# A change to a kernel

A Trainium2 kernel in Tile. Each change is traced through the code before it is run; then its result is given, and at the end why.

## The inputs

From the reference program:

~~~python
D_MODEL = 1024
BATCH = 1
SEQ = 256
DEPTH = 2
GRID_W = 64
CTX_LEN = 256
D_HY = 512
HY_ORDER = 2
HY_SHORT = 3
HY_BANDS = 16
HY_EMB = 1 + 2 * HY_BANDS
HY_HID = 64
HY_COLS = (HY_ORDER + 1) * D_HY
HY_FILT_COLS = HY_ORDER * 2 * D_HY
HY_DECAY_MIN = math.log(1e2) / 1.5
HY_DECAY_MAX = math.log(1e2) / 0.3
D_CF = 512
CF_KERNEL = 31
CF_COLS = 2 * D_CF
D_S5 = 512
S5_GROUP = 16
S5_GROUPS = D_S5 // S5_GROUP
S5_STATE = 64
S5_MAX_RE = -1e-4
N_BRANCH = 3
CF_OFF = HY_COLS
S5_OFF = CF_OFF + CF_COLS
GATE_OFF = S5_OFF + D_S5
IN_COLS = GATE_OFF + N_BRANCH * D_MODEL
D_FF = 2816
N_EXPERTS = 8
TOP_K = 2
D_EXPERT = 3584
N_DENSE = (DEPTH + 1) // 2
N_MOE = DEPTH // 2
ALPHA = (2.0 * DEPTH) ** 0.25
BETA = (8.0 * DEPTH) ** -0.25
LN_EPS = 1e-5
kernel_name = "hybrid_hyena_conformer_s5_moe_dit"
~~~

The reference program's inputs, by name, type and shape:

~~~text
x: float32 [1, 256, 1024]
c: float32 [1, 1024]
ctx: float32 [1, 256, 1024]
c_ctx: float32 [1024]
w_mod: float32 [2, 1024, 6144]
b_mod: float32 [2, 6144]
w_in: float32 [2, 1024, 6144]
hy_short_w: float32 [2, 3, 1536]
hy_short_b: float32 [2, 1536]
hy_f_w1: float32 [2, 33, 64]
hy_f_b1: float32 [2, 64]
hy_f_w2: float32 [2, 64, 64]
hy_f_b2: float32 [2, 64]
hy_f_w3: float32 [2, 64, 2048]
hy_f_b3: float32 [2, 2048]
hy_freq: float32 [2, 2, 64]
hy_decay: float32 [2, 2048]
hy_bias: float32 [2, 2, 512]
w_hy_out: float32 [2, 512, 1024]
cf_dw_w: float32 [2, 31, 512]
cf_dw_b: float32 [2, 512]
cf_ln_g: float32 [2, 512]
cf_ln_b: float32 [2, 512]
w_cf_out: float32 [2, 512, 1024]
s5_a_re: float32 [2, 2, 32, 64]
s5_a_im: float32 [2, 2, 32, 64]
s5_log_dt: float32 [2, 2, 32]
s5_b_re: float32 [2, 2, 32, 64, 16]
s5_b_im: float32 [2, 2, 32, 64, 16]
s5_c_re: float32 [2, 2, 32, 16, 64]
s5_c_im: float32 [2, 2, 32, 16, 64]
s5_d: float32 [2, 512]
s5_w_glu: float32 [2, 512, 512]
s5_b_glu: float32 [2, 512]
w_s5_out: float32 [2, 512, 1024]
w_o: float32 [2, 1024, 1024]
ln1_g: float32 [2, 1024]
ln1_b: float32 [2, 1024]
ln2_g: float32 [2, 1024]
ln2_b: float32 [2, 1024]
ffn_w1: float32 [1, 1024, 2816]
ffn_w3: float32 [1, 1024, 2816]
ffn_w2: float32 [1, 2816, 1024]
moe_router: float32 [1, 1024, 8]
moe_w1: float32 [1, 8, 1024, 3584]
moe_w3: float32 [1, 8, 1024, 3584]
moe_w2: float32 [1, 8, 3584, 1024]
~~~

## The kernel

This version passes the check below. Parts that the changes do not touch are left out, as marked.

~~~python
import itertools
import math
from contextlib import ExitStack, nullcontext
import numpy as np
import concourse.bass as bass
import concourse.tile as tile
from concourse import mybir
FT = mybir.dt.float32
FR = mybir.dt.float32r
I32 = mybir.dt.int32
AF = mybir.ActivationFunctionType
OP = mybir.AluOpType
# ... lines 13 to 17 left out
G = 32
GB = 8
NB = G // GB
# ... lines 21 to 24 left out
NOV = 3
NMS = 5
# ... lines 27 to 38 left out
def tables():
# ... lines 40 to 56 left out
    c["ramp"] = np.broadcast_to(np.arange(64, dtype=f32), (128, 64)).copy()
# ... lines 58 to 63 left out
    c["moec"] = np.broadcast_to(np.concatenate([i8, (i8[None, :] < i8[:, None]).ravel(), CAPS,
                                                np.arange(128)]).astype(f32), (128, 208)).copy()
# ... lines 66 to 68 left out
class Net:
    def __init__(self, tc, ins, out):
# ... lines 71 to 74 left out
        self.es = ExitStack()
    def pool(self, name, bufs=1, **kw):
        return self.tc.tile_pool(name=name, bufs=bufs, **kw)
    def t4(self, shape, name, tag, dt=FT):
        return self.mx.tile(shape, dt, name=name, tag=tag, bufs=self.bufs[tag])
    def t2(self, shape, name, dt=FT):
        return self.mx.tile(shape, dt, name=name, tag="s2", bufs=self.n2)
    def u2(self, shape, name, dt=FT):
        return self.mx.tile(shape, dt, name=name, tag="u2", bufs=self.m2)
    def ps(self, name, tag="mm"):
        return self.psum.tile([128, 512], FT, name=name, tag=tag, bufs=6 if tag == "mm" else 2)
    def quad(self, name, tag, dt=FT):
        t = [self.t4([128, 2, 512], name, tag, dt) for _ in range(2)]
        return [t[j // 2][:, j % 2] for j in range(4)]
    def split(self, h, lo, src, scale=None):
        nc = self.nc
        if scale is None:
            nc.scalar.copy(h, src)
# ... lines 93 to 101 left out
    def wchunk(self, src, n, tags=None):
        nc = self.nc
        r = []
        with nullcontext() if tags else self.tc.high_priority(offset=self.ahead):
# ... lines 106 to 109 left out
            for q in range(2):
                c = slice(q * 512, (q + 1) * 512)
# ... lines 112 to 120 left out
    def exp_exact(self, out, x, n):
        nc = self.nc
        xc = self.u2([128, n], "ex_x")
        nc.vector.tensor_scalar(xc, x, -87.0, 88.0, op0=OP.max, op1=OP.min)
        k = self.u2([128, n], "ex_k")
        nc.vector.tensor_scalar(k, xc, 1.0 / math.log(2.0), MAGIC, op0=OP.mult, op1=OP.add)
        nc.vector.tensor_scalar(k, k, -MAGIC, None, op0=OP.add)
        r = self.u2([128, n], "ex_r")
        nc.vector.scalar_tensor_tensor(r, k, -LN2H, xc, op0=OP.mult, op1=OP.add)
        nc.vector.scalar_tensor_tensor(r, k, -LN2L, r, op0=OP.mult, op1=OP.add)
        p = xc
        nc.vector.tensor_scalar(p, r, 1.0 / 5040.0, None, op0=OP.mult)
        for d in (720.0, 120.0, 24.0, 6.0, 2.0, 1.0):
            nc.vector.scalar_tensor_tensor(p, p, 1.0 / d, r, op0=OP.add, op1=OP.mult)
        nc.vector.tensor_scalar(k, k, 127.0, 8388608.0, op0=OP.add, op1=OP.mult)
        ki = r.bitcast(I32)
        nc.vector.tensor_copy(ki, k)
        nc.vector.scalar_tensor_tensor(out, p, 1.0, r, op0=OP.add, op1=OP.mult)
    def reduce2pi(self, a, n, consts):
        nc = self.nc
        nc.vector.tensor_scalar(n, a, INV2PI, MAGIC, op0=OP.mult, op1=OP.add)
        nc.vector.tensor_scalar(n, n, -MAGIC, None, op0=OP.add)
        for c in consts:
            nc.vector.scalar_tensor_tensor(a, n, -c, a, op0=OP.mult, op1=OP.add)
        nc.vector.tensor_scalar(a, a, -PI, PI, op0=OP.max, op1=OP.min)
    def sincos(self, sn, cs, a):
        nc = self.nc
        nc.scalar.activation(sn, a, AF.Sin)
        nc.scalar.activation(cs, a, AF.Sin, scale=0.5)
        nc.scalar.activation(cs, cs, AF.Square)
        nc.vector.tensor_scalar(cs, cs, -2.0, 1.0, op0=OP.mult, op1=OP.add)
    def s5_scratch(self, l):
        d = self.dram
        return dict(
            we=d.tile([NB, 2, 128, GB * 128], FT, name=f"s5we{l}"),
            wc=d.tile([NB, 2, 128, GB * 128], FT, name=f"s5wc{l}"),
            k=d.tile([NB, GB, 16, 15, 16], FT, name=f"s5kk{l}"),
            tb=d.tile([NB, 128, 2 * GB * 64], FT, name=f"s5tb{l}"),
            mg=d.tile([128, G], FT, name=f"s5mg{l}"),
            u=d.tile([G, 16, 8, 64], FT, name=f"s5u{l}"))
    def s5_pre(self, l):
        nc = self.nc
        tc = "Z" if l == 0 else "XC"
        sc = self.s5sc[l]
        fl = lambda a: a.rearrange("p k g -> p (k g)")
        s = self.u2([128, 16, G], "s5s")
        lr, li, ld, dt, x, ang, n1, den, nr, t1, t2, mg = (s[:, j] for j in range(12))
        ab = s[:, 12:14]
        kept = self.sm.tile([128, 4, G], FT, name="s5k", tag="s5k", bufs=1)
        qr, qi, phi, sd = (kept[:, j] for j in range(4))
        nc.sync.dma_start(s[:, 0:3], self.i["s5a"][l])
        nc.sync.dma_start(sd, self.i["s5d"][l])
        nc.vector.tensor_scalar(lr, lr, -1e-4, None, op0=OP.min)
        self.exp_exact(dt, ld, G)
        nc.vector.tensor_mul(x, lr, dt)
        nc.vector.tensor_mul(ang, li, dt)
        self.reduce2pi(ang, n1, (P1, P2, P3))
        T = [128, 16, G]
        am, ari = (self.t4([128, 2, 16, G], n, tc) for n in ("am", "ari"))
        ae, ma, ar, ai = am[:, 0], am[:, 1], ari[:, 0], ari[:, 1]
        e3 = self.exps[:, :, None].to_broadcast(T)
        nc.vector.tensor_tensor(ma, e3, x[:, None, :].to_broadcast(T), op=OP.mult)
        nc.vector.tensor_tensor(ae, e3, ang[:, None, :].to_broadcast(T), op=OP.mult)
        self.exp_exact(fl(ma), fl(ma), 16 * G)
        nn = self.u2([128, 512], "nn")
        self.reduce2pi(fl(ae), nn, (Q1, Q2))
        self.sincos(fl(ai), fl(ar), fl(ae))
        for h, k8 in ((0, 8), (1, 15)):
            q = slice(64 * h, 64 * h + 64)
            nc.vector.tensor_copy(phi[q], ae[q, k8])
            nc.vector.tensor_copy(mg[q], ma[q, k8])
        nc.sync.dma_start(sc["mg"], mg)
        nc.vector.tensor_mul(fl(ar), fl(ar), fl(ma))
        nc.vector.tensor_mul(fl(ai), fl(ai), fl(ma))
        for h, k1 in ((0, 15), (1, 8)):
            q = slice(64 * h, 64 * h + 64)
# ... lines 197 to 214 left out
        for b in range(NB):
            gs = slice(b * GB, (b + 1) * GB)
            bc = self.u2([128, 4, GB, 16], "bc")
            nc.sync.dma_start(bc, self.i["s5bc"][l, b])
            bb = self.u2([128, 4, GB, 16], "bb")
# ... lines 220 to 230 left out
            cb = [self.u2([128, GB, 48], "cb") for _ in range(2)]
            for r in range(2):
                nc.gpsimd.memset(cb[r], 0.0)
                for d in range(2):
                    h = slice(d * 64, (d + 1) * 64)
# ... lines 236 to 250 left out
            kf = self.u2([128, 2, GB, 16], "kf")
# ... lines 252 to 262 left out
            kt = self.u2([128, 256], "kt")
            nc.scalar.copy(kt, kp)
# ... lines 265 to 267 left out
            nc.scalar.copy(kf, kq.rearrange("p (g d c) -> p d g c", g=GB, d=2))
            kd = self.u2([128, GB, 16], "kd")
            nc.vector.tensor_tensor(kd, sd[:, gs, None].to_broadcast(B),
                                    self.lag0[:, None, :].to_broadcast(B), op=OP.mult)
            nc.vector.tensor_add(kf[:, 0], kf[:, 0], kd)
            for d in range(2):
                for k in range(d, 8):
                    nc.sync.dma_start(sc["k"][b, :, :, 7 * d + k].rearrange("g h c -> h g c"),
                                      kf[k * 16:(k + 1) * 16, d])
            for r in range(2):
                weT = self.t4([128, GB, 128], "weT", "XL")
                for h in range(2):
                    tq = self.ps("tp", "aux")
                    for j in range(4):
                        nc.tensor.transpose(tq[:, j * 128:(j + 1) * 128], wt[r][:, h * 4 + j], self.ident)
                    nc.scalar.copy(weT[:, 4 * h:4 * h + 4].rearrange("p g m -> p (g m)"), tq)
                nc.sync.dma_start(sc["we"][b, r], weT.rearrange("p g m -> p (g m)"))
            yield
            wc = cmul(8, bc[:, 2], bc[:, 3], nci, OP.subtract, nc.gpsimd)
            for r in range(2):
                nc.sync.dma_start(sc["wc"][b, r], wc[r].rearrange("p g m -> p (g m)"))
            yield
            R = [128, GB, 64]
            tr = self.t4([128, 2, GB, 64], "tr", "XL")
            ann = self.t4([128, 2, GB, 64], "ann", tc)
            an, nn = ann[:, 0], ann[:, 1]
            nc.vector.tensor_tensor(an, phi[:, gs, None].to_broadcast(R), self.ramp[:, None, :].to_broadcast(R),
                                    op=OP.mult)
            self.reduce2pi(fl(an), fl(nn), (Q1, Q2))
            self.sincos(fl(tr[:, 1]), fl(tr[:, 0]), fl(an))
            nc.sync.dma_start(sc["tb"][b], tr.rearrange("p r g j -> p (r g j)"))
            yield
    def s5_in(self, l):
        nc = self.nc
        for ct in range(4):
            o = self.in_tile(l, 20 + ct, 0)
            ut = self.u2([128, 8, 64], "ut")
            nc.scalar.copy(ut, o.rearrange("p (j t) -> p t j", t=8))
            nc.sync.dma_start(self.s5sc[l]["u"][8 * ct:8 * ct + 8].rearrange("g c t j -> (g c) t j"), ut)
    def s5_main(self, l, full):
        nc, sm = self.nc, self.sm
        sc = self.s5sc[l]
        mg = sm.tile([128, G], FT, name="mg", tag="mg", bufs=1)
        nc.sync.dma_start(mg, sc["mg"])
        U2 = [self.t4([128, G // 2, 64], "U", "U") for _ in range(2)]
        for t in range(8):
            for h in range(2):
                nc.sync.dma_start(U2[h][t * 16:(t + 1) * 16],
                                  sc["u"][h * 16:(h + 1) * 16, :, t].rearrange("g c j -> c g j"))
        j0 = 0 if full else 32
        nj = 64 - j0
        nq = 128 // nj
        f = lambda a: a.rearrange("p g j -> p (g j)")
        g2 = []
        for b in range(NB):
            gs = slice(b * GB, (b + 1) * GB)
            while len(g2) < (b // 2 + 1 if full else 2):
                g2.append(self.t4([128, 2, 8, 64], "g2", "XL"))
            U = U2[b // 2][:, (b % 2) * GB:(b % 2 + 1) * GB]
            we, wc = [], []
            for r in range(2):
                we.append(self.t4([128, GB, 128], "we", "XL"))
                nc.sync.dma_start(we[r].rearrange("p g m -> p (g m)"), sc["we"][b, r])
            tb = self.t4([128, 2, GB, 64], "tb", "XL")
            nc.sync.dma_start(tb.rearrange("p r g j -> p (r g j)"), sc["tb"][b])
            cs, sn = tb[:, 0], tb[:, 1]
            E = [128, GB, 64]
            ec = self.t4([128, 2, GB, 64], "ec", "XC")
            for r in range(2):
                ep = self.ps("ep", "aux")
                for g in range(GB):
                    nc.tensor.matmul(ep[:, g * 64:(g + 1) * 64], we[r][:, g], U[:, g], start=True, stop=True)
                nc.scalar.copy(ec[0:64, r].rearrange("p g j -> p (g j)"), ep[0:64])
                nc.scalar.copy(ec[64:128, r].rearrange("p g (s j) -> p g s j", s=2),
                               ep[64:128].rearrange("p (g s j) -> p g s j", g=GB, s=2)[:, :, :, ::-1])
            for r in range(2):
                wc.append(self.t4([128, GB, 128], "wc", "XL"))
                nc.sync.dma_start(wc[r].rearrange("p g m -> p (g m)"), sc["wc"][b, r])
            mt = self.t4([128, GB, 128], "mt", "U")
            for t in range(8):
                nc.sync.dma_start(mt[t * 16:(t + 1) * 16],
                                  sc["k"][b].rearrange("g h l c -> h g (l c)")[:, :, t * 16:t * 16 + 128])
            md = self.mx.tile(E, FT, name="md", tag="md5", bufs=1)
            nc.scalar.copy(md, mg[:, gs, None].to_broadcast(E))
            nc.gpsimd.memset(md[:, :, 0:1], 0.0)
            rr = self.t4([128, 2, GB, 64], "rr", "XC")
            for r in range(2):
                t1 = self.u2(E, "t1")
                nc.vector.tensor_tensor(rr[:, r], ec[:, r], cs, op=OP.mult)
                nc.vector.tensor_tensor(t1, ec[:, 1 - r], sn, op=OP.mult)
# ... lines 358 to 361 left out
            sp = self.t4([128, 2, GB, 64], "sp", "XC")
            q = lambda a: a.rearrange("p g (s j) -> p g s j", s=2)
            for r in range(2):
                t1 = self.u2(E, "t1")
                t2 = self.u2(E, "t2")
                for t in (t1, t2):
                    nc.gpsimd.memset(t[:, :, 0:1], 0.0)
                nc.vector.tensor_tensor(t1[:, :, 1:], z[:, r, :, :63], cs[:, :, :63], op=OP.mult)
                nc.vector.tensor_tensor(t2[:, :, 1:], z[:, 1 - r, :, :63], sn[:, :, :63], op=OP.mult)
                nc.vector.tensor_tensor(t1, t1, t2, op=OP.subtract if r == 0 else OP.add)
                nc.scalar.copy(sp[0:64, r], t1[0:64])
                nc.scalar.copy(q(sp[64:128, r])[:, :, :, ::-1], q(t1[64:128]))
            yp = self.ps("yp", "aux")
            n = GB // nq * 16
            e = slice(0, n * 8)
            v = lambda t: t[:, e].rearrange("p (i g c) -> p g i c", i=8, c=16)
            for p in range(GB // nq):
                for s, w in ((U, mt), (sp[:, 0], wc[0]), (sp[:, 1], wc[1])):
                    for q in range(nq):
                        nc.tensor.matmul(v(yp)[q * nj:(q + 1) * nj, p], s[:, p * nq + q, j0:], w[:, p * nq + q],
                                         start=s is U, stop=w is wc[1])
            a = self.u2([128, 512], "ya")
            w = self.u2([128, 512], "yq")
            nc.scalar.activation(w[:, e], yp[:, e], AF.Square)
            nc.vector.scalar_tensor_tensor(w[:, e], w[:, e], 1.0 / 0.044715, yp[:, e], op0=OP.add, op1=OP.mult)
            nc.scalar.activation(w[:, e], w[:, e], AF.Tanh, scale=math.sqrt(2.0 / math.pi) * 0.044715)
            nc.vector.scalar_tensor_tensor(a[:, e], w[:, e], 1.0, yp[:, e], op0=OP.add, op1=OP.mult)
            rows = slice(b * n % 128, b * n % 128 + n)
            for h in range(2):
                o = self.ps("yt", "aux")[rows]
                for i in range(4):
                    nc.tensor.matmul(o[:, i * 128:(i + 1) * 128], a[:, (4 * h + i) * n:(4 * h + i + 1) * n], self.ident,
                                     start=True, stop=True)
                t = slice(4 - 4 * h, 8 - 4 * h)
                for x in range(nq // 2):
                    nc.scalar.copy(g2[b // 2 if full else x][rows, :, t, j0:][:, :, ::-1],
                                   o.rearrange("p (i x q j) -> p x q i j", x=nq // 2, q=2, j=nj)[:, x])
        return [t[:, q] for t in g2 for q in range(2)]
    def s5_glu(self, l, t0, g2):
        nc, sm = self.nc, self.sm
        gb = sm.tile([128, 4], FT, name="gb", tag="gb", bufs=1)
        nc.sync.dma_start(gb, self.i["s5bg"][l])
        nc.vector.tensor_scalar(gb, gb, 0.5, None, op0=OP.mult)
        c0 = t0 // 8
        gH = self.quad("gH", "XL", FR)
        gL = self.quad("gL", "XL", FR)
        so = self.quad("so", "XC")
        nat = lambda a: a.rearrange("p (j t) -> p t j", t=8)[:, :, c0:]
        for j in range(4):
            nc.scalar.copy(nat(gH[j]), g2[j][:, :, c0:])
            nc.vector.tensor_tensor(nat(gL[j]), g2[j][:, :, c0:], nat(gH[j]).bitcast(FT), op=OP.subtract)
        for jp in range(2):
            w = self.wchunk(self.i["s5wg"][l, jp], 8)
            for jj in range(2):
                j = 2 * jp + jj
                o = self.ps("gl")
                for k in range(4):
                    self.mm3(o[:, t0:], w[jj * 4 + k], (gH[k][:, t0:], gL[k][:, t0:]), k == 0, k == 3)
                th = self.t2([128, 512], "gth")
                nc.scalar.activation(th[:, t0:], o[:, t0:], AF.Tanh, scale=0.25, bias=gb[:, j:j + 1])
                nc.vector.scalar_tensor_tensor(nat(so[j]), nat(th), 1.0, g2[j][:, :, c0:], op0=OP.add, op1=OP.mult)
        return so
    def hy_table(self, pool, nm, **kw):
        w = self.stream.tile([128, 2, 512], FT, name="land", tag="land", bufs=self.nland)
        self.nc.sync.dma_start(w, self.i[nm])
        t = [pool.tile([128, 2, 512], FR, name=nm + r, **kw) for r in "hl"]
        self.split(t[0], t[1], w)
        return t
    def hy_filters(self, l):
        nc = self.nc
        zT = self.t2([33, 256], "zT")
        nc.sync.dma_start(zT, self.i["zT"])
        w12 = self.t2([64, 2, 64], "w12")
        nc.sync.dma_start(w12[0:33, 0], self.i["hy_f_w1"][l])
        nc.sync.dma_start(w12[:, 1], self.i["hy_f_w2"][l])
        hc = self.sm.tile([128, 6], FT, name="hc", tag="hc", bufs=1)
# ... lines 438 to 454 left out
        for o in range(2):
# ... lines 456 to 463 left out
            for q in range(2):
                h = self.t4([128, 2, 512], "h", "Y")
                hq.append(h)
                for tt in range(2):
                    win = self.u2([128, 512], "win")
# ... lines 469 to 476 left out
            for r in range(2):
                hh, hl = (self.t4([128, 2, 512], n, "Y", FR) for n in ("hh", "hl"))
                for tt in range(2):
                    hs = self.u2([128, 512], "hs")
                    nc.vector.tensor_tensor(hs, hq[0][:, tt], hq[1][:, tt], op=OP.add if r == 0 else OP.subtract)
                    self.split(hh[:, tt], hl[:, tt], hs)
                for ft in range(2):
                    ko = self.u2([128, 512], "ko")
                    pp = self.ps("kh", "aux")
                    c = slice(r * 256 + ft * 128, r * 256 + ft * 128 + 128)
# ... lines 487 to 491 left out
    def hy_in(self, l, t0, part):
        nc = self.nc
        q = self.quad(f"q{part}", "Q")
# ... lines 495 to 506 left out
    def hy_turn(self, q, s, out):
        nc = self.nc
        for tt in range(2):
# ... lines 510 to 515 left out
            else:
                nc.scalar.copy(out[0][:, tt], tp)
    def hy_conv(self, kk, z, order, sink):
# ... lines 519 to 521 left out
        for ft in range(2):
            zc = self.ps("zc")
            zs = self.ps("zs")
            for r, o in ((0, zc), (1, zs)):
                c = slice(r * 256 + ft * 128, r * 256 + ft * 128 + 128)
# ... lines 527 to 538 left out
        if order == 0:
            for tt in range(2):
                o = self.ps("iv")
                for k in range(4):
                    c = slice(k // 2 * 256 + tt * 128, k // 2 * 256 + tt * 128 + 128)
                    self.mm3(o, [t[:, k % 2, c] for t in self.dfs], y[k], k == 0, k == 3)
                sink(tt, o)
        else:
            for c in range(4):
                o = self.ps("iv")[:, :256]
                cs = slice(c * 128, (c + 1) * 128)
# ... lines 550 to 573 left out
    def hy_second(self, l, z1, x1, seqs):
        k = self.hy_kk(l, 1)
        for s in seqs:
            def sink(c, o, s=s):
                ss = slice(s * 256, (s + 1) * 256)
# ... lines 579 to 581 left out
    def conf_in(self, l, t0):
# ... lines 583 to 588 left out
        for j in range(4):
# ... lines 590 to 594 left out
            ubs.append(ub)
# ... lines 596 to 602 left out
    def conf_conv(self, l, t0, cfp, ubs):
        nc, sm = self.nc, self.sm
        R = (512 - t0) // 64
        dc = self.quad("dc", "Z")
# ... lines 607 to 616 left out
        for j in range(4):
            nc.vector.tensor_sub(dc[j][:, t0:], dc[j][:, t0:], mu[:, t0:])
            sq.append(self.t2([128, 512], "sq"))
# ... lines 620 to 627 left out
        e = slice(nts[0], 4)
# ... lines 629 to 653 left out
    def norm_affine(self, out, x, g, b):
        nc = self.nc
        mv, rs = self.stats(x)
        nc.vector.scalar_tensor_tensor(out, x, mv[:, 0:1], g, op0=OP.subtract, op1=OP.mult)
        nc.vector.scalar_tensor_tensor(out, out, rs[:, 0:1], b, op0=OP.mult, op1=OP.add)
    def ln_rows(self, l, which):
        r = []
        for i in range(2):
            r.append(self.t4([128, 1024], "lnr", "U"))
            self.nc.sync.dma_start(r[i], self.i["lnr"][l, 2 * which + i:2 * which + i + 1].to_broadcast([128, 1024]))
        return r
    def modulate(self, xn, w, sh, sc):
        nc = self.nc
        cs = slice(w * 256, (w + 1) * 256)
        for kp in range(4):
            tp = self.ps("tp")
            f = self.t2([128, 2, 256], "f")
            for j in range(2):
# ... lines 672 to 676 left out
                if k % 2:
                    nc.scalar.activation(f[:, j], t, AF.Identity, scale=sc[:, k, w:w + 1], bias=sh[:, k, w:w + 1])
                    nc.scalar.copy(self.hh[:, k, cs], f[:, j])
                else:
                    nc.scalar.activation(self.hh[:, k, cs], t, AF.Identity, scale=sc[:, k, w:w + 1],
                                         bias=sh[:, k, w:w + 1])
                    nc.vector.tensor_scalar(f[:, j], t, sc[:, k, w:w + 1], sh[:, k, w:w + 1],
# ... lines 684 to 688 left out
    def mods_half(self, l, part, h, fast, tag):
# ... lines 690 to 702 left out
        for c in range(4):
            w = self.t4([128, 1024], "mw", "Z" if fast and tag == "XL" and h == 1 and c > 1 and part == 0 else tag)
# ... lines 705 to 719 left out
        if fast:
            row = self.t2([2, 512], "mrow")
            nc.scalar.copy(row, pp[0:2])
# ... lines 723 to 732 left out
    def row(self, cols, r, tag="aux", bufs=2):
        nc = self.nc
        for h in range(2):
# ... lines 736 to 740 left out
            nc.scalar.copy(r[:, h * 512:(h + 1) * 512], pp)
# ... lines 742 to 746 left out
    def project(self, o, w, t0=0):
        for a in ((0, 256), (256, 512)) if self.parts > 0 and t0 == 0 else ((t0, 512),):
            t = slice(*a)
# ... lines 750 to 757 left out
    def merge(self, l, t0, first, br, src, scale, mm):
        nc = self.nc
        bH = self.quad("bH", "K", FR)
        bL = self.quad("bL", "XC", FR)
        for j in range(4):
            self.split(bH[j][:, t0:], bL[j][:, t0:], src[j][:, t0:], scale=scale)
        for kp in range(4):
            if first:
                mm.append(self.t4([128, 2, 512], "mm", "Y"))
            ths = []
            for jj in range(2):
                ths.append(self.gate(l, t0, br * 8 + 2 * kp + jj))
# ... lines 770 to 781 left out
    def residual(self, xr, nts, grow, acc, cs):
        for nt in nts:
            t = self.t2([128, 512], "pr")
            self.nc.vector.tensor_mul(t, acc[nt], grow[nt // 2][:, cs])
            self.nc.vector.tensor_add(xr[nt][:, cs], xr[nt][:, cs], t)
    def proj_res(self, l, t0, mm, nts, grow, xr):
        mH, mL = [], []
        for kp in range(4):
            a = self.t4([128, 2, 512], "mH", "Z", FR)
            b = self.t4([128, 2, 512], "mL", "XL", FR)
            for j in range(2):
                self.split(a[:, j, t0:], b[:, j, t0:], mm[kp][:, j, t0:], scale=0.5)
                mH.append(a[:, j])
                mL.append(b[:, j])
        acc = {nt: self.ps("acc") for nt in nts}
        def part(nt, c4, w):
            t = slice(nt * 128, (nt + 1) * 128)
            for k2 in range(2):
                k = c4 * 2 + k2
                self.mm3(acc[nt], (mH[k][:, t], mL[k][:, t]), w[k2], k == 0, k == KD - 1)
# ... lines 802 to 805 left out
        self.residual(xr, nts, grow, acc, slice(0, 512))
        tags = (("XC", "XC"), ("XC", "XC"), ("K", "K"), ("XL", "XL"))
        w = [self.wchunk(self.i["w_o"][l, 1, c4], 2, tags[c4]) for c4 in range(4)]
        for nt in nts:
            acc[nt] = self.ps("acc")
            for c4 in range(4):
                part(nt, c4, w[c4])
            self.residual(xr, (nt,), grow, acc, slice(512, 1024))
    def ffn(self, xr, grow):
        nc = self.nc
        for f0, f1, tags in ((0, 4, "ZZ"), (4, 8, "ZZ"), (8, 14, "ZZU"), (14, 22, "ZUZU")):
            gH, gL = [], []
            for f in range(f0, f1):
                if f % 2 == 0:
                    tag = tags[f // 2 - f0 // 2]
                    gH.append(self.t4([128, 2, 512], "fgH", tag, FR))
                    gL.append(self.t4([128, 2, 512], "fgL", tag, FR))
                pr = []
                for w in ("ffn_w1", "ffn_w3"):
# ... lines 825 to 827 left out
                    pr.append(o)
# ... lines 829 to 833 left out
            for h in range(2):
                pa = [self.ps("pa") for _ in range(4)]
                for pi in range(f0 // 2, f1 // 2):
                    w = self.wchunk(self.i["ffn_w2"][pi, h], 2)
                    q = pi - f0 // 2
                    for nt in range(4):
                        t = slice(nt * 128, (nt + 1) * 128)
# ... lines 841 to 844 left out
                self.residual(xr, range(4), grow, pa, slice(h * 512, (h + 1) * 512))
    def pump(self, n=1):
        while n > 0 and self.bg:
            if next(self.bg[0], self) is self:
                self.bg.pop(0)
            else:
                n -= 1
    def both(self, a, bs):
        b = itertools.chain(*bs)
        end = object()
        while True:
            x = next(a, end)
            yield
            for _ in range(2):
                y = next(b, end)
                yield
            if x is end and y is end:
                return
    def run(self, g):
        for _ in g:
            pass
# ... lines 866 to 873 left out
    def route(self, xr):
        nc, sm, c = self.nc, self.sm, self.const
        self.acc = self.big.tile([128, 4, 1024], FT, name="macc", tag="hl", bufs=1)
# ... lines 877 to 879 left out
        for a in range(2):
            h = xn[2 + a]
            self.norm_affine(h, xr[2 + a], scr, shr)
# ... lines 883 to 887 left out
        for k in range(0, KD, 2):
# ... lines 889 to 893 left out
            nc.scalar.copy(hTs[k // 4][:, k % 4:k % 4 + 2], tp.rearrange("p (j t) -> p j t", j=2))
# ... lines 895 to 946 left out
        self.rankp, self.combp = ([c.tile([128, 2, n], FT, name=f"{nm}{n}") for n in (8, NOV)] for nm in ("rkp", "cbp"))
# ... lines 948 to 968 left out
        def rest():
# ... lines 970 to 984 left out
            for j in range(NOV):
# ... lines 986 to 995 left out
            self.ovi = c.tile([128, NOV + 1], I32, name="ovi")
            nc.vector.tensor_copy(self.ovi, od[:, 8:9 + NOV])
        return rest
    def gather(self, pos, b=0):
        nc, p = self.nc, self.ep
        light = b == 1 or 4 <= pos < 8
        oh = p.tile([128, 2, 128], FR, name="oh", tag="oh", bufs=1)
        ohf = p.tile([128, 2, 128], FT, name="ohf", tag="ohf", bufs=1)
        rk = p.tile([128, 2], FT, name="rk", tag="rk", bufs=2)
        nc.vector.tensor_scalar(rk, self.rankp[pos // 8][:, :, pos % 8], -128.0 * b, None, op0=OP.add)
        for a in range(2):
            m = 64 if light else 128
            for c in range(0, 128, m):
                nc.vector.tensor_scalar(ohf[:, a, c:c + m], self.iota[:, :m], rk[:, a:a + 1], None, op0=OP.is_equal)
        nc.scalar.copy(oh, ohf)
        xs = []
        for parts in ((0, 1),) if light else ((0,), (1,)):
            xg = p.tile([128, KD, 128], FR, name=f"xg{parts[0]}", tag="xg", bufs=8)
            m = 128 // len(parts)
            for q in range(2):
                o = self.psum.tile([128, 512], FT, name="xgp", tag="mm", bufs=3)
                for kk in range(4):
                    k = 4 * q + kk
                    for i, r in enumerate(parts):
                        for a in range(2):
                            nc.tensor.matmul(o[:, kk * 128 + i * m:kk * 128 + (i + 1) * m],
                                             self.hm[:, r, a, k * 128:(k + 1) * 128],
                                             oh[:, a, :m], start=a == 0, stop=a == 1)
                nc.scalar.copy(xg[:, 4 * q:4 * q + 4].rearrange("p k s -> p (k s)"), o)
            xs.append(xg)
        tp = self.psum.tile([128, 512], FT, name="otp", tag="tr", bufs=1)
        for a in range(2):
            nc.tensor.transpose(tp[:, a * 128:(a + 1) * 128], ohf[:, a], self.ident)
        ot = p.tile([128, 2, 128], FR, name="ot", tag="ot", bufs=4)
        nc.scalar.copy(ot.rearrange("p a s -> p (a s)"), tp[:, :256])
        return xs, ot
    def mload(self, src):
        nc, p = self.nc, self.ep
        w = p.tile([128, 2048], FT, name="mland", tag="mland", bufs=5)
        nc.sync.dma_start(w, src)
        r = []
        for q in range(2):
# ... lines 1038 to 1040 left out
            r.append((h, lo))
# ... lines 1042 to 1048 left out
    def up(self, nm, e, ch, xgs):
        ps = [self.psum.tile([128, 512], FT, name="mp", tag="mm", bufs=3) for _ in xgs]
        for q in range(2):
            w = self.mload(self.i[nm][e, ch, :, q * 2048:(q + 1) * 2048])
            for b, xg in enumerate(xgs):
                for kk in range(4):
                    k = 4 * q + kk
                    c = slice(kk % 2 * 512, kk % 2 * 512 + 512)
                    self.mmx(ps[b], xg, k, [a[:, c] for a in w[kk // 2]], k == 0, k == KD - 1)
        return ps
    def up1(self, e, ch, xgs):
        pr = []
        for xg, ps in zip(xgs, self.up("moe_w1", e, ch, xgs)):
            pr.append(self.ep.tile([128, 512], FT, name="ms", tag="ms", bufs=NMS))
            if len(xg) == 2:
                self.nc.scalar.activation(pr[-1], ps, AF.Silu)
            else:
                self.nc.scalar.copy(pr[-1], ps)
        return pr
    def up3(self, e, ch, xgs, pr):
        nc, p = self.nc, self.ep
        gs = []
        for xg, pb, ps in zip(xgs, pr, self.up("moe_w3", e, ch, xgs)):
# ... lines 1072 to 1078 left out
            else:
                p3 = p.tile([128, 512], FT, name="ms3", tag="ms", bufs=NMS)
                nc.scalar.copy(p3, ps)
# ... lines 1082 to 1090 left out
            gs.append(g)
        return gs
    def down(self, w, g, q, f, h, y, start, stop):
        c = slice(h * 512, (h + 1) * 512)
        self.mmx(y, g, f, [a[:, c] for a in w[f - 2 * q]], start, stop)
    def back(self, pos, y, ot, first=False):
        nc, p = self.nc, self.ep
        for q in range(2):
            c = slice(q * 512, (q + 1) * 512)
            yt = y[q]
            if pos >= 7:
                yt = p.tile([128, 512], FT, name="yt", tag="ms", bufs=NMS)
                nc.vector.tensor_mul(yt, y[q], self.g2[:, c])
# ... lines 1104 to 1107 left out
            for a in range(2):
# ... lines 1109 to 1112 left out
                d = self.acc[:, a, c]
# ... lines 1114 to 1117 left out
    def residue(self, y0):
        nc = self.nc
        self.g2 = self.ep.tile([128, 1024], FT, name="g2", tag="xg", bufs=8)
        with self.tc.issue_after(self.last):
            self.row(self.mo[1, 5][:, :, 1], self.g2, "mm", 3)
        yield
        for a in range(2):
            nc.sync.dma_start(y0[:, a], self.xm[:, a])
            nc.vector.tensor_mul(self.acc[:, a], self.acc[:, a], self.g2)
            nc.vector.scalar_tensor_tensor(self.acc[:, a], y0[:, a], ALPHA, self.acc[:, a],
# ... lines 1128 to 1130 left out
    def steps(self, todo, then=None):
        left = None
        def down(pos, ch, e, gs, Y, ot):
            if ch == 0:
                Y.extend(self.psum.tile([128, 512], FT, name="y", tag="y", bufs=4) for _ in range(2))
            ws = []
            for q in range(2):
                ws.append(self.mload(self.i["moe_w2"][e, ch, :, q * 2048:(q + 1) * 2048]))
                if pos != 7 or ch < 6:
                    for f in (2 * q, 2 * q + 1):
                        for h in range(2):
                            self.down(ws[q], gs, q, f, h, Y[h], ch == 0 and f == 0, ch == 6 and f == 3)
            if pos == 7 and ch == 6:
                for h in range(2):
                    for f in range(4):
                        self.down(ws[f // 2], gs, f // 2, f, h, Y[h], False, f == 3)
            if ch == 6:
                self.bg.append(self.back(pos, Y, ot, pos == 1))
        for pos, e, g in todo:
            Y = []
            for ch in range(7):
                if ch == 5 and then:
                    then(pos)
                pr = self.up1(e, ch, [g[0]])
                yield
                if left:
                    down(*left)
                    yield
                left = pos, ch, e, self.up3(e, ch, [g[0]], pr)[0], Y, g[1]
                yield
        down(*left)
        self.pump(1000)
        yield
# ... lines 1164 to 1178 left out
                        nc.vector.tensor_copy(t, y)
                    else:
                        nc.vector.tensor_add(t, t, y)
            yield
    def experts(self, rest):
        nc, tc = self.nc, self.tc
        order = (1, 4, 2, 5, 3, 6, 7)
        turns = [21 * i + d for i, ds in ((1, (1, 5, 9, 13, 17)), (3, (1, 5, 9, 13, 17)), (5, (1, 7, 13)), (6, (4,)))
                 for d in ds]
        with self.pool("moe", reuse_waits="tile") as self.ep, self.pool("psumm", space=PSUM) as self.psum:
            load = lambda t, j: nc.sync.value_load(t[0:1, j:j + 1], min_val=0, max_val=7)
            self.fold = self.ep.tile([128, 64], FT, name="fold", tag="fold", bufs=1)
            nc.vector.tensor_add(self.fold, self.ident[:, :64], self.ident[:, 64:])
            g = {1: self.gather(1)}
            rest()
            g0 = []
            y0 = self.acc[:, 2:4]
            first = self.steps0(load(self.odi, 0), g0, y0)
            def then(pos):
                if pos != order[-1]:
                    nxt = order[order.index(pos) + 1]
                    g[nxt] = self.gather(nxt)
            for n, _ in enumerate(self.steps(((pos, load(self.odi, pos), g.pop(pos)) for pos in order), then)):
                self.pump()
                if n < 2:
                    g0.append(self.gather(0, n))
                if n in turns:
                    next(first)
                    if n == turns[-1]:
                        self.bg += [self.back(0, [y0[:, b, :512], y0[:, b, 512:]], g0[b][1]) for b in range(2)]
                        self.bg.append(self.residue(y0))
            self.pump(1000)
            nov = nc.values_load(self.ovi[0:1, NOV:NOV + 1], min_val=0, max_val=NOV)
            with ExitStack() as es:
                for j in range(NOV):
                    es.enter_context(tc.If(nov >= j + 1))
                    self.run(self.steps([(8 + j, load(self.ovi, j), self.gather(8 + j))]))
    def store_x(self, dst, xr, nts):
        for nt in nts:
            self.nc.sync.dma_start(dst[:, nt], xr[nt])
    def load_x(self, src, nts, tag, scale=False):
        xr = {}
        for nt in nts:
            xr[nt] = self.t4([128, 1024], "xr", tag)
            self.nc.sync.dma_start(xr[nt], src[:, nt])
            if scale:
                self.nc.scalar.mul(xr[nt], xr[nt], ALPHA)
        return xr
    def prepare(self, xr, ws, sh, sc, tag=None):
        for w in ws:
            xn = []
            for nt in (2 * w, 2 * w + 1):
                xn.append(self.t4([128, 1024], "xn", tag) if tag else xr[nt])
                self.norm(xn[-1], xr[nt])
            self.modulate(xn, w, sh, sc)
    def mixer(self, l, xin):
        nc = self.nc
        full = l == 0
        nts = (0, 1, 2, 3) if full else (2, 3)
        ws = (0, 1) if full else (1,)
        t0 = 0 if full else 256
        self.hsw = self.sm.tile([128, 12, 4], FT, name="hsw", tag="hsw", bufs=1)
        nc.sync.dma_start(self.hsw, self.i["hysw"][l])
        self.s5_in(l)
        self.pump(1000)
        v = self.hy_in(l, t0, 2)
        x0 = self.hy_in(l, t0, 0)
        g2 = self.s5_main(l, full)
        z1 = self.hy_first(l, v, x0, ws)
        x1 = self.hy_in(l, t0, 1)
        ho = self.hy_second(l, z1, x1, ws)
        cf = self.conf_in(l, t0)
        mm = []
        so = self.s5_glu(l, t0, g2)
        self.rate = 0
        if full:
            self.bg = [self.mods(0, p, "XL", fast=p == 2) for p in range(2, 6)]
            self.rate = 3
        self.merge(l, t0, True, 2, so, 0.25, mm)
        self.merge(l, t0, False, 0, ho, None, mm)
        co = self.conf_conv(l, t0, *cf)
        self.merge(l, t0, False, 1, co, None, mm)
        self.pump(1000)
        xr = self.load_x(xin, nts, "Q", True)
        grow = {w: self.row(self.mo[l, 2][:, :, w], self.t4([128, 1024], "g1r", "U")) for w in ws}
        gb = self.ln_rows(l, 0)
        self.proj_res(l, t0, mm, nts, grow, xr)
        return xr, gb
    def body(self, dbg=None):
        nc, tc = self.nc, self.tc
        e = self.es.enter_context
        dbg = dbg or {}
        self.ahead, self.nland, self.nwh = 200, 4, 3
        self.n2, self.m2 = 4, 4
        self.bufs = dict(XL=6, XC=4, Q=4, Z=5, Y=4, K=2, U=4)
        self.const = e(self.pool("const"))
        self.dram = e(self.pool("dram", space=DRAM))
        self.md = e(self.pool("md"))
        self.sm = e(self.pool("sm"))
        self.big = e(self.pool("big"))
        mixing = ExitStack()
        self.psum = mixing.enter_context(self.pool("psum", space=PSUM))
        self.dftp = mixing.enter_context(self.pool("dftp"))
        self.stream = mixing.enter_context(self.pool("stream"))
        self.mx = mixing.enter_context(self.pool("mx"))
        c = self.const
        self.mo, self.bg, self.rate = {}, [], 0
        self.parts = 0
        self.s5sc = [self.s5_scratch(l) for l in range(2)]
        self.kd = [self.dram.tile([2, 2, 128, 2, 512], FT, name=f"kd{l}") for l in range(2)]
        xs = self.dram.tile([128, 4, 1024], FT, name="xs")
        self.xm = self.dram.tile([128, 2, 1024], FT, name="xm")
        self.hh = self.big.tile([128, KD, 512], FR, name="hh", tag="hh", bufs=1)
        self.hl = self.big.tile([128, KD, 512], FR, name="hl", tag="hl", bufs=1)
        self.sv = c.tile([128, KD, 2], FT, name="sv")
        with tc.high_priority():
            nc.sync.dma_start(self.sv, self.i["cv"])
            nc.scalar.activation(self.sv, self.sv, AF.Silu)
        self.mhalf = c.tile([128, 4], FT, name="mhalf")
        nc.vector.memset(self.mhalf, -0.5)
        self.ones512 = c.tile([128, 128], FT, name="ones512")
        nc.vector.memset(self.ones512, 1.0 / 512.0)
        self.one = c.tile([128, 1], FT, name="one")
        nc.vector.memset(self.one, 1.0)
        self.ident = c.tile([128, 128], FT, name="ident")
        nc.sync.dma_start(self.ident, self.i["ident"])
        self.exps = c.tile([128, 16], FT, name="exps")
        nc.sync.dma_start(self.exps, self.i["exps"])
        self.lag0 = c.tile([128, 16], FT, name="lag0")
        nc.sync.dma_start(self.lag0, self.i["lag0"])
        self.ramp = c.tile([128, 64], FT, name="ramp")
        nc.sync.dma_start(self.ramp, self.i["ramp"])
        al = (0, 1, 2, 3)
        with tc.high_priority():
            m = [self.mods_half(0, p // 2, p % 2, True, t)
                 for p, t in enumerate(("XL", "XL", "Y", "XC"))]
            for _ in range(3):
                next(m[0], None)
            xr = self.load_x(self.i["xin"], al, "Q")
            for g in m:
                self.run(g)
            self.prepare(xr, (0, 1), self.mo[0, 0], self.mo[0, 1])
        self.bg = [self.s5_pre(0), self.hy_filters(0)]
        self.pump(1000)
        self.dfs = self.hy_table(self.dftp, "dfs")
        xr, gb = self.mixer(0, self.i["xin"])
        self.parts = 4
        for w in (0, 1):
            for nt in (2 * w, 2 * w + 1):
                self.norm_affine(xr[nt], xr[nt], *gb)
            self.prepare(xr, (w,), self.mo[0, 3], self.mo[0, 4], "Y")
        if "x0a" in dbg:
            self.store_x(dbg["x0a"], xr, al)
        for nt in al:
            nc.scalar.mul(xr[nt], xr[nt], ALPHA)
        grow = {w: self.row(self.mo[0, 5][:, :, w], self.t4([128, 1024], "g2r", "K")) for w in (0, 1)}
        self.bg += [self.hy_filters(1), self.both(self.s5_pre(1), [self.mods(1, p) for p in range(6)])]
        self.rate = 3
        self.ffn(xr, grow)
        self.pump(1000)
        gb = self.ln_rows(0, 1)
        self.parts = 4
        for w in (0, 1):
            for nt in (2 * w, 2 * w + 1):
                self.norm_affine(xr[nt], xr[nt], *gb)
            if w:
                self.store_x(xs, xr, (2, 3))
            self.prepare(xr, (w,), self.mo[1, 0], self.mo[1, 1])
        if dbg.get("stop") != 0:
            xr, gb = self.mixer(1, xs)
            for nt in (2, 3):
                self.norm_affine(xr[nt], xr[nt], *gb)
            if "x1a" in dbg:
                self.store_x(dbg["x1a"], xr, (2, 3))
            rest = self.route(xr)
        mixing.close()
        if dbg.get("stop") is None:
            self.experts(rest)
            for a in range(2):
                self.norm_affine(self.acc[:, a], self.acc[:, a], self.acc[:, 2], self.acc[:, 3])
                nc.sync.dma_start(self.out[0, a * 128:(a + 1) * 128], self.acc[:, a])
        self.es.close()
def pack(inputs):
    f32 = np.float32
    I = {k: np.asarray(v) for k, v in inputs.items()}
    L = 2
    C = np.ascontiguousarray
    p = tables()
    tok = np.concatenate([I["ctx"][0], I["x"][0]], 0)
    p["xin"] = C(tok.reshape(4, 128, 1024).transpose(1, 0, 2))
    p["cv"] = C(np.stack([I["c_ctx"], I["c"][0]], -1).reshape(8, 128, 2).transpose(1, 0, 2))
    def cols(w):
        lead, kk, nn = w.shape[:-2], w.shape[-2] // 128, w.shape[-1] // 128
        a = w.reshape(lead + (kk, 128, nn, 128))
        o = len(lead)
        a = a.transpose(tuple(range(o)) + (o + 2, o + 1, o, o + 3))
        return C(a.reshape(lead + (nn, 128, kk * 128)))
    def pairs(w):
        a = cols(w)
        return C(a.reshape(L, a.shape[1] // 2, 2, 128, -1).transpose(0, 1, 3, 2, 4)
                 .reshape(L, a.shape[1] // 2, 128, -1))
    p["w_mod"] = C(I["w_mod"].reshape(L, 4, 2, 128, 12, 512).transpose(0, 4, 1, 3, 2, 5).reshape(L, 12, 4, 128, 1024))
    p["b_mod"] = C(I["b_mod"].reshape(L, 6, 8, 128).transpose(0, 1, 3, 2))
    p["w_in"] = cols(I["w_in"])
    ch = np.arange(512).reshape(2, 2, 4, 2, 16), np.arange(512).reshape(4, 2, 4, 16)
    pm = [ch[0].transpose(0, 3, 1, 2, 4).ravel(), ch[1].transpose(2, 0, 1, 3).ravel()]
    order = lambda w: np.stack([w[l][pm[l]] for l in range(L)])
    p["s5wg"] = pairs(np.stack([I["s5_w_glu"][l][pm[l]][:, pm[l]] for l in range(L)]))
    p["w_bo"] = C(np.stack([pairs(I["w_hy_out"]), pairs(I["w_cf_out"]), pairs(order(I["w_s5_out"]))], 1))
    p["w_o"] = C(I["w_o"].reshape(L, 4, 2, 128, 2, 512).transpose(0, 4, 1, 3, 2, 5).reshape(L, 2, 4, 128, 1024))
    p["router"] = C(I["moe_router"][0].reshape(8, 128, 8).transpose(1, 0, 2))
    for n in ("moe_w1", "moe_w3"):
        p[n] = C(I[n][0].reshape(8, 8, 128, 7, 512).transpose(0, 3, 2, 1, 4).reshape(8, 7, 128, 4096))
# ... lines 1392 to 1406 left out
    dp = lambda a: a.transpose(0, 1, 3, 2).reshape(L, 128, G)
    p["s5a"] = C(np.stack([dp(I["s5_a_re"]), dp(I["s5_a_im"]),
                           np.repeat(I["s5_log_dt"][:, :, None, :], 64, 2).reshape(L, 128, G)], 2))
    b4 = lambda a: a.transpose(0, 1, 3, 2, 4).reshape(L, 128, G, 16)
    c4 = lambda a: a.transpose(0, 1, 4, 2, 3).reshape(L, 128, G, 16)
    p["s5bc"] = C(np.stack([b4(I["s5_b_re"]), b4(I["s5_b_im"]), c4(I["s5_c_re"]), c4(I["s5_c_im"])], 2)
                  .reshape(L, 128, 4, NB, GB, 16).transpose(0, 3, 1, 2, 4, 5))
    p["s5d"] = C(np.tile(I["s5_d"].reshape(L, G, 16).transpose(0, 2, 1), (1, 8, 1)))
# ... lines 1415 to 1429 left out
~~~

## The check

Each version is built for the chip and then run in the instruction-level simulator with its race detector on. The run must end, and the outputs must be finite and agree with the reference within bounds. A version can fail by a data race, a semaphore race, a deadlock, NaN or inf, wrong values, a read of memory that it has not written, or a refusal by the build. The simulator fills memory that was never written with NaN and refuses most reads of bytes that still belong to an earlier tile. Tile gives a tile its slot at its first write; tiles of one tag take their slots in the order in which the code first writes them, while other ready work may be reordered; a deadlock over slots is found when the kernel is built.

## Change 1, to the kernel above

~~~diff
--- before.py
+++ after.py
@@ -1208,11 +1208,20 @@
                         self.bg += [self.back(0, [y0[:, b, :512], y0[:, b, 512:]], g0[b][1]) for b in range(2)]
                         self.bg.append(self.residue(y0))
             self.pump(1000)
+            res = self.ep.tile([128, 2, 1024], FT, name="res", tag="mland", bufs=5)
+            self.result(res)
             nov = nc.values_load(self.ovi[0:1, NOV:NOV + 1], min_val=0, max_val=NOV)
-            with ExitStack() as es:
-                for j in range(NOV):
-                    es.enter_context(tc.If(nov >= j + 1))
-                    self.run(self.steps([(8 + j, load(self.ovi, j), self.gather(8 + j))]))
+            with tc.If(nov >= 1):
+                with ExitStack() as es:
+                    for j in range(NOV):
+                        if j:
+                            es.enter_context(tc.If(nov >= j + 1))
+                        self.run(self.steps([(8 + j, load(self.ovi, j), self.gather(8 + j))]))
+                self.result(res)
+    def result(self, res):
+        for a in range(2):
+            self.norm_affine(res[:, a], self.acc[:, a], self.acc[:, 2], self.acc[:, 3])
+            self.nc.sync.dma_start(self.out[0, a * 128:(a + 1) * 128], res[:, a])
     def store_x(self, dst, xr, nts):
         for nt in nts:
             self.nc.sync.dma_start(dst[:, nt], xr[nt])
@@ -1354,9 +1363,6 @@
         mixing.close()
         if dbg.get("stop") is None:
             self.experts(rest)
-            for a in range(2):
-                self.norm_affine(self.acc[:, a], self.acc[:, a], self.acc[:, 2], self.acc[:, 3])
-                nc.sync.dma_start(self.out[0, a * 128:(a + 1) * 128], self.acc[:, a])
         self.es.close()
 def pack(inputs):
     f32 = np.float32
~~~

### Trace

1. The diff, in order.
   - `experts`, after `self.pump(1000)`: a new tile `res`, [128, 2, 1024] fp32, from pool `self.ep`, tag `mland`, bufs 5; then a first `self.result(res)`.
   - The overflow nest: the j = 0 `tc.If` becomes an explicit outer `with tc.If(nov >= 1)`; j = 1, 2 still enter nested Ifs through the ExitStack; a second `self.result(res)` follows the stack, inside the outer If.
   - New method `result`: for a = 0, 1, `norm_affine` from `self.acc[:, a]` into `res[:, a]`, with `self.acc[:, 2]` and `self.acc[:, 3]`, then a sync DMA to 128 rows of `self.out`.
   - `body`: the old in-place final norm and its output DMA are removed.

2. Shape and space of `res`. It takes 2·1024·4 = 8192 bytes per partition. `mload` makes `mland` as [128, 2048] fp32, also 8192 bytes. The tag's slot is the maximum of its tiles and bufs stays 5, so the pool does not grow.

3. Does the second use of `res` starve `mland`? `res` is first written before the If and last read inside it, after up to three overflow experts. It therefore holds one of five slots and leaves four. Each overflow `steps` does seven `ch` trips, each with two loads for w1, two for w3 and two for w2.
   - `up` loads one tile per q and consumes it before the next q.
   - `down` has `ws` with two loads. The case that loads both before any matmul is `pos == 7 and ch == 6`; overflow positions are 8, 9, 10, so they consume each as it is loaded.
   - Lines 1038 to 1040, which produce `(h, lo)`, are left out. Even if a landing tile lived until its matmuls, one to two would be needed at once, and the next load waits only on earlier consumers.

   Slots come from a free pool, so a load takes one of the four others and need not wait for `res`. First-write order also agrees: `res` comes after every pos 7 load and before every pos 8 load. No cycle appears.

4. Can `res` get its first slot? Its writer, the first DVE op of `norm_affine`, needs `acc` final and a free `mland` slot. All main-order loads are used by `steps` by the end of its last `down(*left)`, and none of those consumers depends on `res`. It is obtained.

5. Is `acc` complete at the first `result`? Turns end at 21·6+4 = 130, when two `back(0, ...)` calls and `residue(y0)` are appended to `bg`. The `steps` loop has 7·7·3 yields, less one for the missing first `left`, plus the final one: 147, so n runs 0..146 and 130 occurs. The following `self.pump(1000)` runs every remaining generator. Thus the residual `y0*ALPHA + acc*g2` is traced before `result`.

6. Who writes `acc[:, 2]` and `acc[:, 3]` as norm gain and bias? `y0 = self.acc[:, 2:4]` first holds the pos 0 sums, then `xm` rows. Lines 1128 to 1130, at the end of `residue`, are left out. The removed `body` code read those same two slices right after `experts` with no load between. Between the old and new read points stands only the overflow nest, whose printed writes go to `d = self.acc[:, a, c]` with a in 0, 1. The values must then already be in place at the earlier read.

7. Does the early norm damage the overflow sum? The old code wrote the result over `acc[:, a]`; that would break a later `back`. The new one writes `res[:, a]` and leaves `acc` unchanged, so `back` for pos ≥ 7, which multiplies by `self.g2` and works on `self.acc[:, a, c]`, adds to the raw sum. The second `result` normalises the fuller sum. With nov = 0 the first output stands; with nov = 1, 2 or 3 the second call is reached, because it sits in the outer If after the nested ones exit.

8. Is every overflow `back` issued before the second norm? `steps` ends with `down(*left)`, which appends `back` at ch 6, then `self.pump(1000)`. `self.run` exhausts the generator. Yes, for the last j too.

9. Two DMAs write the same rows of `self.out`. Are they ordered? The Trainium skill's DMA page says that two DMAs on one queue are not ordered by that queue, so sync issue order gives nothing. The chain through `res` does: the first DMA reads `res[:, a]`; the second `norm_affine` overwrites `res[:, a]`, so its first DVE write waits for that DMA's completion (WAR); the second DMA waits for the last DVE write (RAW). The skill page says that the full count of 16 means all data landed, which covers the output write as well. Holds for a = 0 and a = 1 separately.

10. Reads of `acc` by the first `result` against writes by the overflow `back`: a same-tile WAR on tracked accesses, with generated waits. The same covers the second norm reading after `back`.

11. Operands of `norm_affine` with distinct out and x: `scalar_tensor_tensor(out, x, mv, g)` reads two [128, 1024] SBUF inputs, both starting at partition 0, and writes `res` fully before the second op reads `out`. No quadrant mismatch, no PSUM, no unwritten bytes. `stats` is left out; it was already called after `mixing.close()`, so its tiles do not come from a mixing pool, and `self.sm` and `self.big` remain open here.

12. Control flow. `nov` is loaded before the outer If. j = 0 runs directly under it, j = 1 under `nov >= 2`, j = 2 under `nov >= 3` nested. That is the old condition set. Code after a nested If inside an outer If is new in this kernel; a wait there on work in the untaken nested branch must be met on both paths. Tile owns all those semaphores, and the old code likewise had work after the whole nest waiting on `acc` written in untaken branches. Also a tile made outside and last touched inside the If already exists: `self.g2` in tag `xg`.

13. Removed waits: the old final norm ran after the `moe` and `psumm` pools closed. The new ops use `self.ep` while it is open; the last DMA reads `res` before the pool's release. `body` needs nothing else from the removed lines.

14. Weighing. No step gave a failure. The riskiest new access is the second write of `self.out` beside the first; the overwrite of `res` by the second `norm_affine`, forced to wait for the first DMA, closes it. The remaining doubt is the held `mland` slot, which leaves four for loads that need at most two, and the tail after a nested If. The forecast is a pass.

Verdict before the run: it passes the check (chance of passing: 83 in 100).

### Result

The version deadlocked.

~~~text
DeadlockException: Deadlock detected!
Tile mland_23914 (needed by I-23849, BassTileConditionalBlock from kernel.py::1215) is waiting for a slot of tag 'mland' (without tag= or offset=, a tile's tag is its name) of pool 'moe' (bufs=5); only 1 of that tag's slots is held (by res_22696), but this control-flow block can't start until as many are free as its body uses.
If the tiles on a line above must be live at the same time, raise bufs= for their tag or give some of them another tag.
  line 1432, in kernel: with tile.TileContext(nc, schedule_with_timeline_sim=True) as tc:
~~~

## Trying a fix

The message says that the conditional block at line 1215, a nested `tc.If` entered through `with ExitStack() as es:`, waits for `mland` slots. One of the five is held by `res_22696`, and the block cannot start until as many are free as its body uses. The change makes `res` before the If and passes it to `self.result(res)` inside, so its slot is released only after the nested block that waits. With one slot held, four can be free, so the body must need all five. Each overflow expert calls `mload` 7·6 = 42 times in that tag, whatever few are live together. The repair has to keep no `mland` tile live across the block's start. A tile made inside each `result` call does so without a sixth slot of 8192 bytes per partition.

~~~diff
--- before.py
+++ after.py
@@ -1209,6 +1209,5 @@
                         self.bg.append(self.residue(y0))
             self.pump(1000)
-            res = self.ep.tile([128, 2, 1024], FT, name="res", tag="mland", bufs=5)
-            self.result(res)
+            self.result()
             nov = nc.values_load(self.ovi[0:1, NOV:NOV + 1], min_val=0, max_val=NOV)
             with tc.If(nov >= 1):
@@ -1218,6 +1217,7 @@
                             es.enter_context(tc.If(nov >= j + 1))
                         self.run(self.steps([(8 + j, load(self.ovi, j), self.gather(8 + j))]))
-                self.result(res)
-    def result(self, res):
+                self.result()
+    def result(self):
+        res = self.ep.tile([128, 2, 1024], FT, name="res", tag="mland", bufs=5)
         for a in range(2):
             self.norm_affine(res[:, a], self.acc[:, a], self.acc[:, 2], self.acc[:, 3])
~~~

The first `res` ends at its output DMAs, before the block, so all five slots can become free. The second is made after the loads. The new risk is the two writes of `self.out`, no longer chained by one tile. The body needs all five slots, so some load should reuse the first `res` slot after its DMAs complete, and the last norm follows the loads' consumers. A pass is likely. Chance of passing: 82 in 100.

The patched version passed the check.

With no `mland` tile live across the block the version builds, which bears out the cause, and the run found no race on `self.out`; the patched version was not run on a chip. By the diff's count `with tc.If(nov >= 1):` is line 1214, and 1215 is `with ExitStack() as es:`. The patch cures the fault for the check and keeps the early result. It gives up the order through one tile `res`: no run tested slot reuse alone.

## Why change 1 failed

The rule comes from the message, which says of this block that it can't start until as many slots of the tag are free as its body uses. Here `res`, written before the nested block and last accessed after it, cannot be released first, so each waits for the other. Before the change, no printed `mland` tile was made before the overflow nest and used inside it. The landing tiles of `steps` had been consumed, and the final norm worked in place on `self.acc`.

On a chip. The build stops while the instructions are being ordered, so no program exists and nothing reaches a chip.

The trace in hindsight. Step 3 went wrong: "a load takes one of the four others and need not wait for `res`". It counted landing tiles live at once, as in straight-line code. It never asked what a conditional block needs before it may start. The shared `tag="mland", bufs=5` and the use of `res` on both sides of the nested `tc.If(nov >= j + 1)` were printed; the exact admission rule appears only in the message.

Step 12 took `self.g2` as a precedent. That tile holds one of eight `xg` slots, while the overflow gathers make two `xg` tiles each, six for three experts: seven free slots suffice. `mland` has no such margin.

Step 14 called the held slot only a remaining doubt and ranked the two writes of `self.out` as riskier. The chain in step 9 through one `res` was never run: the patched version makes a new `res` in each call of `result`, and it passed.

To carry over. When a tile is written before a `tc.If`, a nested one included, and is used after it but not inside it, check its tag: the body's need for that tag's slots, up to `bufs`, must fit in the slots left free when the block starts, not merely in what the body keeps live at one time.
